# A change to a kernel

A Trainium2 kernel in raw Bass. Each change is traced through the code before it is run; then its result is given, and at the end why.

## The inputs

From the reference program:

~~~python
D_MODEL = 1024
BATCH = 1
SEQ = 256
DEPTH = 2
DEC_BATCH = 8
DEC_SEQ = 4
PAST_LEN = 2048
PAGE_SIZE = 128
HEAD_DIM = 64
ROT_DIM = HEAD_DIM // 4
ROPE_THETA = 500000.0
EPS = 1e-6
Q_BLOCK = 128
H_DSA = 4
D_DSA = H_DSA * HEAD_DIM
H_IDX = 8
D_IDX = 64
TOPK_MAX = 256
DIL_PATTERNS = ((128, 1), (512, 4), (2048, 16))
N_DIL_GROUPS = 3
H_PER_DIL = 2
H_DIL = H_PER_DIL * N_DIL_GROUPS
D_DIL = H_DIL * HEAD_DIM
H_SSD = 6
P_SSD = HEAD_DIM
D_SSD = H_SSD * P_SSD
G_SSD = 2
N_SSD = 128
CONV_W = 4
CONV_DIM = D_SSD + 2 * G_SSD * N_SSD
CHUNK = 128
D_MIX = D_DSA + D_DIL + D_SSD
SPLIT_SIZES = (D_DSA, D_DSA, D_DSA, D_DSA, H_IDX * D_IDX, D_IDX, H_IDX,
               D_DIL, D_DIL, D_DIL, D_DIL, D_SSD, CONV_DIM, H_SSD)
D_PROJ = 4 * D_DSA + H_IDX * D_IDX + D_IDX + H_IDX + 4 * D_DIL + D_SSD + CONV_DIM + H_SSD
kernel_name = 'hybrid_dsa_dilated_ssd_decode_step'
~~~

The reference program's inputs, by name, type and shape:

~~~text
x_prompt: float32 [1, 256, 1024]
x_sample: float32 [8, 4, 1024]
cache_dsa_kv: float32 [2, 160, 128, 2, 4, 64]
cache_dsa_kidx: float32 [2, 160, 128, 64]
cache_dil0: float32 [2, 8, 128, 2, 2, 64]
cache_dil1: float32 [2, 8, 512, 2, 2, 64]
cache_dil2: float32 [2, 8, 2048, 2, 2, 64]
state_conv: float32 [2, 8, 3, 896]
state_ssd: float32 [2, 8, 6, 64, 128]
page_table: int32 [8, 16]
final_norm_w: float32 [1024]
norm_w: float32 [2, 1024]
w_in: float32 [2, 1024, 4430]
w_out: float32 [2, 1024, 1024]
conv_w: float32 [2, 4, 896]
conv_b: float32 [2, 896]
dt_bias: float32 [2, 6]
a_log: float32 [2, 6]
d_skip: float32 [2, 6]
ssd_norm_w: float32 [2, 384]
~~~

## The kernel

This version passes the check below. Parts that the changes do not touch are left out, as marked.

~~~python
import itertools
from contextlib import ExitStack
import numpy as np
import concourse.bass as bass
from concourse import mybir
F32 = mybir.dt.float32
F16 = mybir.dt.float16
BF16 = mybir.dt.bfloat16
I32 = mybir.dt.int32
ALU = mybir.AluOpType
ACT = mybir.ActivationFunctionType
AX = mybir.AxisListType
P = 128
DEPTH = 2
D_MODEL = 1024
KT = D_MODEL // P
TP = 256
NB, NQ = 8, 4
TS = NB * NQ
T = TP + TS
NPG = 16
# ... lines 22 to 34 left out
QI, KI, MISC, QA, KA, QC, VA, KC, GA, VC, XBC, GC, ZZ = 0, 4, 5, 6, 8, 10, 13, 15, 18, 20, 23, 30, 33
NTILE = 36
# ... lines 37 to 40 left out
PSLOTS = 32
# ... lines 42 to 45 left out
YPAIR = 320
NGRP = 2 * NPG
EARLY = 9
RAW = 3
NPAIR = NGRP // 2
LATE = EARLY + NPAIR
# ... lines 52 to 55 left out
VALUES0 = 19
WVALUES0 = 22
# ... lines 58 to 85 left out
KVV0 = NGRP
# ... lines 87 to 96 left out
def bank_plan():
    uses = []
    def use(name, bank):
        uses.append((name, bank))
    def proj(i):
        use(f"proj{i}", i % 2)
# ... lines 103 to 114 left out
    for s in range(NPAIR):
# ... lines 116 to 124 left out
        proj(EARLY + s)
# ... lines 126 to 128 left out
    for n in range(NCOUNT):
        use(f"count{n}", 4)
# ... lines 131 to 137 stand in the diff
    use("ad", 6)
    use("dnt", 5)
# ... lines 140 to 147 stand in the diff
    use("dp", 4)
    use("dpn", 5)
# ... lines 150 to 153 left out
    use("do", 6)
    for qt in range(2):
        for name, bank in (("0a", 3), ("1a", 7), ("0b", 5), ("1b", 4)):
            use(f"pd{qt}{name}", bank)
        if qt == 0:
            use("lastj", 4)
# ... lines 160 to 174 stand in the diff
            use(f"y{h // 2}", (4, 0, 4)[h // 2])
    use("dot", 6)
# ... lines 177 to 204 left out
def build(nc, a):
    plan, _ = bank_plan()
    with ExitStack() as ctx:
        def sb(name, shape, dt=F32):
            return ctx.enter_context(nc.sbuf_tensor(name, shape, dt))
# ... lines 210 to 219 left out
        xn = sb("xn", [P, KT, T])
        rstd = sb("rstd", [P, T])
        w = sb("w", [P, 2, KT, 256])
        pt = sb("pt", [P, PSLOTS, T])
# ... lines 224 to 248 left out
        srow = sb("srow", [P, NPG * P + 4])
# ... lines 250 to 255 left out
        state = sb("state", [P, NB, 384])
# ... lines 257 to 264 left out
        drow = sb("drow", [P, 3, 132])
# ... lines 266 to 281 left out
        kidx += [srow[:, 1024 * n:1024 * n + 1024] for n in range(2)]
        xwb = pt[0:32, QA:QA + 11, :].rearrange("p a n -> p (a n)")[:, 0:NB * 384].rearrange("p (b n) -> p b n", b=NB)
        btok = sb("btok", [P, 3, 256])
# ... lines 285 to 290 stand in the diff
        yb = xn[:, 5:8, :]
        bank = [ctx.enter_context(nc.psum_tensor(f"bank{i}", [P, 512], F32)) for i in range(8)]
        S = {name: ctx.enter_context(nc.semaphore(name))
             for name in ("x_in0", "x_in1", "ptab_in", "pages_in", "rows_ready", "prm_in", "cst_in", "const_in", "ones_set", "zeroed", "qcz_zero", "act_chain", "dve_chain", "y_out", *PER)}
        def bank_of(use):
            return bank[plan[use][0]]
        def filled(use):
            return S[f"filled{plan[use][0]}"]
        def drained(use):
            return S[f"drained{plan[use][0]}"]
        def nth(layer, what, n=None):
            if n is None:
                what, n = f"filled{plan[what][0]}", plan[what][1] + 1
            return layer * PER[what] + n
        def before(layer, use):
            return layer * PER[f"filled{plan[use][0]}"] + plan[use][1]
# ... lines 307 to 309 left out
            def next(self):
                self.n += 1
                return self.semaphore
# ... lines 313 to 318 left out
        def prmc(L, name, i=0, rows=slice(0, P)):
            o = PR[name][0] + i
            return prm[rows, L, o:o + 1]
        def ptile(i, lo=0, hi=T, rows=slice(0, P)):
            return pt[rows, slot_of(i), lo:hi]
# ... lines 324 to 341 left out
        def _(sync):
# ... lines 343 to 346 left out
            def load_w(layer, item):
                sync.dma_start(w[:, item % 2, :, :].rearrange("p k n -> p (k n)"),
                               a["w"][bass.ds(layer, 1), item].rearrange("o p n -> (o p) n")).then_inc(S[f"w_in{item % 2}"], 16)
            def load_index(layer, at, qs=range(4)):
                for q in qs:
                    for r, page in enumerate(pages_loaded(mybir.EngineType.SP, NPG * at + 4 * q)):
                        j = 4 * q + r
                        sync.dma_start(kidx[at][half(j % 2), (j // 2) * P:(j // 2 + 1) * P],
                                       a["ki"][bass.ds(page + layer * N_POOL, 1)].rearrange("o p n -> (o p) n")).then_inc(S[f"kv_in{at}"], 16)
# ... lines 356 to 361 left out
            def load_dil(layer, item):
                sync.dma_start(dil[:, item % 2, :],
                               a["dil"][bass.ds(layer, 1), item].rearrange("o p n -> (o p) n")).then_inc(S[f"dil_in{item % 2}"], 16)
# ... lines 365 to 371 left out
            for L in range(DEPTH):
                def next_w(i):
                    use = f"proj{i}" if i < NTILE else f"out{i - NTILE}"
                    sync.wait_ge(filled(use), nth(L, use))
                    load_w(L, i // 2 + 2)
                def next_kv(item):
                    pair = item // 2
                    if item < KVV0 and pair % 4 == 3:
                        sync.wait_ge(filled(f"ks{pair // 4}"), nth(L, f"ks{pair // 4}"))
                    else:
                        used = pair + 1 - pair // 4 if item < KVV0 else NPAIR - 4 + item - KVV0 + 1
                        sync.wait_ge(S["kv_used"], nth(L, "kv_used", used))
                    load_kv(L, item + NKV)
                def next_dil(item):
                    if item == NB - 1:
                        sync.wait_ge(filled("dk"), nth(L, "dk"))
                    else:
                        sync.wait_ge(S["dil_used"], nth(L, "dil_used", item + 1 if item < NB else item))
                    load_dil(L, item + 2)
# ... lines 391 to 399 left out
                else:
                    for i in (1, 3, 5):
                        next_w(i)
# ... lines 403 to 408 left out
                next_w(7)
                for s in range(NPAIR):
                    next_kv(2 * s)
                    next_kv(2 * s + 1)
                    if WINDOW0 <= s < WINDOW0 + NB:
# ... lines 414 to 436 stand in the diff
                    load_dil(L + 1, 1)
                    sync.wait_ge(filled("so"), nth(L, "so"))
                    load_index(L + 1, 0)
                    next_w(NTILE + 1)
                    load_index(L + 1, 1)
                    next_w(NTILE + 3)
# ... lines 443 to 450 left out
            for n in range(2):
                sync.wait_ge(S["xn_ready"], DEPTH * PER["xn_ready"] + 4 * n + 4)
                sync.dma_start(a["y"][:, 4 * n:4 * n + 4, :], xn[:, 4 * n:4 * n + 4, :]).then_inc(S["y_out"], 16)
            sync.wait_ge(S["y_out"], 32)
        @block.gpsimd
        def _(pool):
            index_keys = a["ki"].rearrange("o p n -> (o p) n")
            def gather_index(layer, at):
                for n in range(NPG // 2):
                    c = (at - NKV) * (NPG // 2) + n
                    pool.indirect_dma_start(kidx[at][:, n * P:(n + 1) * P], None, index_keys,
                                            bass.IndirectOffsetOnAxis(ap=keyrow[:, layer, c:c + 1], axis=0)).then_inc(S[f"keys_in{at}"], 16)
# ... lines 463 to 469 left out
            for L in range(DEPTH):
                ly = bass.ds(L, 1)
                def keep_part(use):
                    n = next(kept)
                    of, b, part = bass.ds(n // 32, 1), n % 32 // 4, n % 4
                    pool.wait_ge(filled(use), nth(L, use))
                    step = (WINS[2] - NQ) * 64
                    pool.dma_start(a["keep2"][of, b, part * step:(part + 1) * step],
                                   a["buf2"][of, b, 4 * 256 + part * step:4 * 256 + (part + 1) * step]).then_inc(S["copied"], 16)
                    if part < 2:
                        pool.dma_start(a[f"keep{part}"][of, b], a[f"buf{part}"][of, b, 4 * 256:]).then_inc(S["copied"], 16)
                for i in ((7, 8, 12, 16, 20), (0, 1, 2, 3, 4, 5, 6, 8, 14, 20))[L]:
                    keep_part(f"proj{i}")
                pool.wait_ge(S["roped"], nth(L, "roped", len(ROPED)))
                pool.wait_ge(drained(f"proj{VC + 2}"), nth(L, f"proj{VC + 2}"))
# ... lines 485 to 491 stand in the diff
                keep_part("xs0")
                pool.wait_ge(S["xws_ready"], nth(L, "xws_ready", 1))
# ... lines 494 to 502 stand in the diff
                pool.wait_ge(S["hfin_ready"], nth(L, "hfin_ready", 1))
                pool.dma_start(a["p_ssd"][ly].rearrange("o p n -> (o p) n"), hfin[:, :]).then_inc(S["p_out"], 16)
                keep_part("out0")
                if L + 1 < DEPTH:
                    gather_index(L + 1, 5)
                keep_part("out1")
# ... lines 509 to 511 left out
                keep_part("out2")
# ... lines 513 to 517 left out
                pool.dma_start(a["s_ssd"][ly].rearrange("o p a n -> (o p) a n"), state[:, :, :]).then_inc(S["s_out"], 16)
# ... lines 519 to 522 left out
        def _(act):
# ... lines 524 to 533 left out
            def load_index(layer):
                for q in range(4):
                    for r, page in enumerate(pages_loaded(mybir.EngineType.Activation, 3 * NPG + 4 * q)):
                        j = 4 * q + r
                        act.dma_start(kidx[3][half(j % 2), (j // 2) * P:(j // 2 + 1) * P],
                                      a["ki"][bass.ds(page + layer * N_POOL, 1)].rearrange("o p n -> (o p) n")).then_inc(S["key3_in"], 16)
# ... lines 540 to 542 left out
            for L in range(DEPTH):
                chain = Chain(S["act_chain"])
                def evac(i):
                    act.wait_ge(filled(f"proj{i}"), nth(L, f"proj{i}"))
                    src = bank_of(f"proj{i}")
                    gate = GA <= i < VC or i >= GC
                    fn, use = ACT.Silu if gate else ACT.Copy, drained(f"proj{i}")
                    if i == XBC:
                        act.wait_ge(filled("pdots13"), nth(L, "pdots13"))
                    if i == MISC:
                        act.activation(misc[:, :], src[0:64, 0:T], fn).then_inc(use, 1)
                    elif XBC <= i < XBC + NXBC:
                        n = i - XBC
                        if n >= 2:
                            act.wait_ge(S["cin_used"], nth(L, "cin_used", n - 1))
                        seqs = cin[:, n % 2, 3 + TP:].rearrange("p (b j) -> p b j", j=7)
                        act.activation(cin[:, n % 2, 3:3 + TP], src[:, 0:TP], fn).then_inc(chain.next(), 1)
                        act.activation(seqs[:, :, 0:3], cst[:, L, n, :].rearrange("p (b j) -> p b j", j=3), fn).then_inc(chain.next(), 1)
                        act.activation(seqs[:, :, 3:7], src[:, TP:T].rearrange("p (b j) -> p b j", j=NQ), fn).then_inc(use, 1)
                    else:
                        act.activation(ptile(i), src[:, 0:T], fn).then_inc(use, 1)
                def conv_tanh(n):
                    act.wait_ge(S["cin_used"], nth(L, "cin_used", n + 1))
                    act.activation(ptile(XBC + n, 0, TP), cacc[:, n % 2, 0:TP], ACT.Tanh).then_inc(chain.next(), 1)
# ... lines 567 to 592 left out
                def tokens(name, tt, lo, hi):
                    r = slice(0, rows_of(tt))
                    act.wait_ge(filled(f"{name}{tt}"), nth(L, f"{name}{tt}"))
                    act.activation(vtok[r, tt, lo:hi], bank_of(f"{name}{tt}")[r, 0:hi - lo], ACT.Copy).then_inc(drained(f"{name}{tt}"), 1)
# ... lines 597 to 602 left out
                def prompt_turned(qt):
                    if qt == 1:
                        act.wait_ge(S["pv0_done"], nth(L, "pv0_done", 1))
                    for kt in range(qt + 1):
                        act.wait_ge(filled(f"pat{qt}{kt}"), nth(L, f"pat{qt}{kt}"))
                        act.activation(pst_a[kt].rearrange("p j n -> p (j n)"), bank_of(f"pat{qt}{kt}")[:, :], ACT.Copy).then_inc(drained(f"pat{qt}{kt}"), 1)
# ... lines 609 to 614 left out
                def dilated_turned(qt):
                    act.wait_ge(filled("pao" if qt == 0 else "pdo0"), nth(L, "pao" if qt == 0 else "pdo0"))
                    for g in range(3):
# ... lines 618 to 620 left out
                        act.activation(dst[:, :, 0:qt + 1, :], src[:, :, 0:qt + 1, :], ACT.Copy).then_inc(drained(f"pdt{qt}{g}"), 1)
# ... lines 622 to 657 left out
                act.activation(srow[:, :], srow[:, :], ACT.Exp, bias=st4[:, 1:2], accum_out=st4[:, 2:3]).then_inc(S["sexp"], 1)
                evac(LATE + 1)
                act.wait_ge(S["sdexp_in"], nth(L, "sdexp_in", 1))
                act.activation(drow[:, :, :], drow[:, :, :], ACT.Exp, bias=st4b[:, 1:2], accum_out=st4b[:, 2:3]).then_inc(S["sdexp"], 1)
                conv_tanh(1)
                prompt_exp(0)
                for jg in range(4):
                    act.wait_ge(filled(f"pt{jg}"), nth(L, f"pt{jg}"))
                    act.activation(sct[:, 4 * jg:4 * jg + 4, :].rearrange("p j n -> p (j n)"), bank_of(f"pt{jg}")[:, :],
                                   ACT.Copy).then_inc(drained(f"pt{jg}"), 1)
# ... lines 668 to 676 stand in the diff
                    act.activation(qcz[:, :].rearrange("p (g b q n) -> p g b q n", g=3, b=NB, n=QPITCH)[:, g, :, :, QCZ0:QCZ0 + 2],
                                   bank_of("dp")[:, g * P:(g + 1) * P].rearrange("p (q n) -> p q n", n=32)[:, :, 0:2 * NB].rearrange(
                                       "p q (b h) -> p b q h", h=2), ACT.Copy).then_inc(drained("dp") if g == 2 else chain.next(), 1)
                act.wait_ge(filled("dpn"), nth(L, "dpn"))
                act.activation(dsn[:, :, :].rearrange("p g n -> p (g n)"), bank_of("dpn")[0:32, 0:384], ACT.Copy).then_inc(drained("dpn"), 1)
                conv_tanh(3)
                prompt_exp(1)
                evac(LATE + 4)
                prompt_turned(1)
                conv_tanh(4)
                evac(LATE + 5)
                conv_tanh(5)
                dilated_exp(0)
# ... lines 690 to 712 stand in the diff
                    if h >= 2:
                        act.wait_ge(S["g_ready"], nth(L, "g_ready", h - 1))
                    act.wait_ge(S["lin"], nth(L, "lin", h + 1))
                    act.activation(ea[:, h % 2, :], src[:, 0:T], ACT.Exp).then_inc(S["ea_ready"], 1)
                    for c in range(2):
# ... lines 718 to 729 stand in the diff
                def group_root(n):
                    act.wait_ge(filled(f"gn{n}"), nth(L, f"gn{n}"))
# ... lines 732 to 749 left out
        def _(pe):
            pe.wait_ge(S["ones_set"], 1)
            def mm(out, lhsT, rhs, start=True, stop=True, **k):
                return pe.matmul(out, lhsT, rhs, start=start, stop=stop, skip_group_check=True, **k)
# ... lines 754 to 762 left out
            for L in range(DEPTH):
                def bit_count(n):
# ... lines 765 to 767 left out
                    mm(out[:, 0:1], segsum[:, 0:P], cnt[:, 0:1]).then_inc(filled(f"count{n}"), 1)
# ... lines 769 to 882 left out
                def prompt_values(qt):
                    for kt in range(qt + 1):
                        pe.wait_ge(drained(f"pat{qt}{kt}"), nth(L, f"pat{qt}{kt}"))
                    if qt == 0:
                        pe.wait_ge(drained("pao"), before(L, "pao"))
                    for hp in range(2):
                        for h2 in range(2):
                            for kt in range(qt + 1):
                                ins = mm(bank_of("pao")[half(h2), hp * 256 + qt * P:hp * 256 + (qt + 1) * P],
                                         vtok[:, kt, (2 * hp + h2) * 64:(2 * hp + h2 + 1) * 64],
                                         pst_a[kt][:, 2 * h2 + hp, :], start=(kt == 0), stop=(kt == qt))
                    if qt == 0:
                        ins.then_inc(S["pv0_done"], 1)
                    else:
                        ins.then_inc(filled("pao"), 1)
                def dilated_dots(qt):
                    nk = P * (qt + 1)
                    for h2 in range(2):
                        for name, gs in (("a", (0, 1)), ("b", (2,))):
                            pe.wait_ge(drained(f"pd{qt}{h2}{name}"), before(L, f"pd{qt}{h2}{name}"))
                            out = bank_of(f"pd{qt}{h2}{name}")
                            for g in gs:
                                ins = mm(out[:, (g % 2) * 256:(g % 2) * 256 + nk], ptile(QC + g, qt * P, (qt + 1) * P, half(h2)),
                                         ptile(KC + g, 0, nk, half(h2)))
                            ins.then_inc(filled(f"pd{qt}{h2}{name}"), 1)
# ... lines 908 to 917 left out
                def dilated_values(qt):
                    pe.wait_ge(drained(f"pdo{qt}"), before(L, f"pdo{qt}"))
                    out = bank_of(f"pdo{qt}")
                    for g in range(3):
                        pe.wait_ge(drained(f"pdt{qt}{g}"), nth(L, f"pdt{qt}{g}"))
                        for h2 in range(2):
                            for kt in range(qt + 1):
                                ins = mm(out[half(h2), g * P:(g + 1) * P],
                                         vtok[:, kt, 256 + g * P + 64 * h2:256 + g * P + 64 * h2 + 64],
                                         pst_c[g][:, 2 * h2 + kt, :], start=(kt == 0), stop=(kt == qt))
                    ins.then_inc(filled(f"pdo{qt}"), 1)
                def value_group(grp):
                    item = KVV0 + grp
                    slot = item % NKV
                    if grp % 8 == 0:
                        pe.wait_ge(drained(f"pt{grp // 8}"), nth(L, f"pt{grp // 8}"))
                    pe.wait_ge(S[f"kv_in{slot}"], nth(L, f"kv_in{slot}", kv_count(item)))
                    for r, (b, j) in enumerate(pages_of(item)):
                        rows = slice(32 * (b // 2), 32 * (b // 2) + 32)
                        ins = mm(bank_of("so")[rows, (b % 2) * 256:(b % 2 + 1) * 256], sct[:, j, rows],
                                 kv[:, slot, r * 256:(r + 1) * 256], start=False)
                    if grp < NGRP - 1:
                        ins.then_inc(S["kv_used"], 1)
                    else:
                        ins.then_inc(filled("so"), 1)
                def window_values(b):
                    if b == 0:
                        pe.wait_ge(drained("dp"), nth(L, "dp"))
                        pe.wait_ge(drained("dpn"), nth(L, "dpn"))
                        pe.wait_ge(drained("do"), before(L, "do"))
                        for g in range(3):
                            mm(bank_of("do")[:, g * P:(g + 1) * P], dsn[:, g, :], vtok[0:32, 2, 256 + g * P:256 + (g + 1) * P], start=(g == 0))
                    ins = windows(NB + b, bank_of("do"), qcz[:, :], False, False)
                    if b < NB - 1:
                        ins.then_inc(S["dil_used"], 1)
                    else:
                        ins.then_inc(filled("do"), 1)
# ... lines 955 to 1021 left out
                mm(out[:, 1:2], segsum[:, P:2 * P], cnt[:, 1:2]).then_inc(filled("ties"), 1)
                proj(LATE)
                pe.wait_ge(S["mask_ready"], nth(L, "mask_ready", 1))
                for c in range(4):
# ... lines 1026 to 1028 left out
                    mm(bank_of(f"msk{c}")[:, :], B("expand", rows), maskbf[rows, 0:512]).then_inc(filled(f"msk{c}"), 1)
                rows = slice(96, 128)
                pe.wait_ge(drained("msk4"), before(L, "msk4"))
                mm(bank_of("msk4")[:, 0:4], B("expand", rows), maskbf[rows, 512:516]).then_inc(filled("msk4"), 1)
# ... lines 1033 to 1045 left out
                for g in range(3):
                    ins = mm(bank_of("dnt")[:, g * 32:(g + 1) * 32], qcbd[:, g, :, :].rearrange("p q n -> p (q n)"),
                             ptile(KC + g, TP, T))
                ins.then_inc(filled("dnt"), 1)
                prompt_dots(0)
                proj(LATE + 2)
                pe.wait_ge(S["sprob"], nth(L, "sprob", 1))
                for jg in range(4):
                    pe.wait_ge(drained(f"pt{jg}"), before(L, f"pt{jg}"))
                    out = bank_of(f"pt{jg}")
                    for r in range(4):
                        j = 4 * jg + r
                        ins = turn(out[:, r * P:(r + 1) * P], srow[:, j * P:(j + 1) * P], P)
                    ins.then_inc(filled(f"pt{jg}"), 1)
# ... lines 1060 to 1081 stand in the diff
                    ins = turn(out[0:32, g * P:(g + 1) * P], dx[:, g, :], P)
# ... lines 1083 to 1099 stand in the diff
                pe.wait_ge(drained("lastj"), before(L, "lastj"))
                out = bank_of("lastj")
# ... lines 1102 to 1131 stand in the diff
                    for c in range(2):
# ... lines 1133 to 1166 stand in the diff
                        pe.wait_ge(drained(f"y{h // 2}"), before(L, f"y{h // 2}"))
                    y = bank_of(f"y{h // 2}")
                    for c in range(2):
                        mm(y[r, c * P:(c + 1) * P], xw[:, c, hs], lg[:, h % 2, c * P:(c + 1) * P], start=(c == 0))
                    mm(y[r, TP:T], xw[0:32, 2, hs], lg[0:32, h % 2, TP:T], start=False)
                    ins = mm(y[r, P:TP], h1[:, hs], cs[:, h % 2, 0:P], start=False)
                    if h % 2 == 0:
                        ins.then_inc(S["yh_used"], 1)
                    else:
                        for b in range(NB):
                            ins = mm(y[:, YPAIR + 2 * NQ * b:YPAIR + 2 * NQ * (b + 1)], state[:, b, (h - 1) * HEAD:(h + 1) * HEAD],
                                     cs[:, :, P + NQ * b:P + NQ * b + NQ], start=False)
# ... lines 1179 to 1186 stand in the diff
                    ins = turn(bank_of("dot")[:, g * P:(g + 1) * P], drow[:, g, 0:P], P)
                ins.then_inc(filled("dot"), 1)
                def state_sums(b):
# ... lines 1190 to 1192 left out
                    for g in range(2):
                        ins = mm(out[:, g * 192:(g + 1) * 192], btok[0:32, 2, g * P:(g + 1) * P], xwb[:, b, g * 192:(g + 1) * 192])
# ... lines 1195 to 1207 left out
                turn(bank_of("sot")[:, 0:P], srow[:, 512:512 + P], P).then_inc(filled("sot"), 1)
# ... lines 1209 to 1243 left out
        def _(dve):
# ... lines 1245 to 1256 left out
            def weighted(N, k):
                dve.tensor_scalar(xn[:, k, :], x[:, k, :], prmc(N, "nw", k), None, ALU.mult).then_inc(S["xn_ready"], 1)
# ... lines 1259 to 1262 left out
            for L in range(DEPTH):
                chain = Chain(S["dve_chain"])
                tt_, ts_, stt = dve.tensor_tensor, dve.tensor_scalar, dve.scalar_tensor_tensor
                def rope(n):
                    i = ROPED[n]
                    dve.wait_ge(drained(f"proj{i}"), nth(L, f"proj{i}"))
                    dve.stream_shuffle(out=tmp[:, :], in_=ptile(i), mask=PARTNER).then_inc(chain.next(), 1)
                    dve.wait_ge(S["dve_chain"], chain.n)
                    tt_(tmp[:, :], tmp[:, :], C("sin"), ALU.mult).then_inc(chain.next(), 1)
                    tt_(ptile(i), ptile(i), C("cos"), ALU.mult).then_inc(chain.next(), 1)
                    dve.wait_ge(S["dve_chain"], chain.n)
                    tt_(ptile(i), ptile(i), tmp[:, :], ALU.add).then_inc(S["roped"], 1)
                    dve.wait_ge(S["roped"], nth(L, "roped", n + 1))
                def conv(n):
                    dve.wait_ge(drained(f"proj{XBC + n}"), nth(L, f"proj{XBC + n}"))
# ... lines 1278 to 1336 left out
                def prompt_mask(qt):
# ... lines 1338 to 1341 left out
                    tt_(acc, acc, C("tri2", 256 - nk, 256), ALU.add).then_inc(chain.next(), 1)
# ... lines 1343 to 1430 left out
                def dilated_gated(qt):
                    dve.wait_ge(filled(f"pdo{qt}"), nth(L, f"pdo{qt}"))
                    dve.wait_ge(drained(f"proj{GC + 2}"), nth(L, f"proj{GC + 2}"))
                    gate = pt[:, gc:gc + 3, qt * P:(qt + 1) * P]
                    tt_(gate, bank_of(f"pdo{qt}")[:, 0:384].rearrange("p (g k) -> p g k", g=3), gate, ALU.mult).then_inc(drained(f"pdo{qt}"), 1)
# ... lines 1436 to 1457 left out
                for k in range(KT):
# ... lines 1459 to 1462 left out
                    tt_(xn[:, k, :], xn[:, k, :], rstd[:, :], ALU.mult).then_inc(S["xn_ready"], 1)
# ... lines 1464 to 1473 left out
                for g in range(2):
                    tt_(wi[:, g, :], src[:, 0:32], C("wimask", 32 * g, 32 * g + 32), ALU.mult).then_inc(chain.next(), 1)
# ... lines 1476 to 1491 left out
                tt_(sc[96:128, 512:516], bank_of("newsegs")[96:128, 0:4], C("newmask", rows=slice(96, 128)), ALU.add).then_inc(drained("newsegs"), 1)
# ... lines 1493 to 1552 left out
                tt_(lim[:, 1:2], lim[:, 0:1], src[:, 1:2], ALU.subtract).then_inc(drained("ties"), 1)
# ... lines 1554 to 1556 left out
                tt_(hit[:, :], hit[:, :], eqs[:, :], ALU.add).then_inc(chain.next(), 1)
# ... lines 1558 to 1560 left out
                for c in range(4):
# ... lines 1562 to 1564 left out
                    tt_(srow[:, c * 512:(c + 1) * 512], srow[:, c * 512:(c + 1) * 512], src[:, :], ALU.add).then_inc(drained(f"msk{c}"), 1)
                dve.wait_ge(filled("msk4"), nth(L, "msk4"))
                src = bank_of("msk4")
                tt_(srow[:, NPG * P:], srow[:, NPG * P:], src[:, 0:4], ALU.add).then_inc(drained("msk4"), 1)
                dve.wait_ge(drained("msk3"), nth(L, "msk3"))
                dve.wait_ge(drained("msk4"), nth(L, "msk4"))
                dve.tensor_reduce(st4[:, 0:1], srow[:, :], AX.X, ALU.max).then_inc(chain.next(), 1)
# ... lines 1572 to 1586 left out
                for g in range(3):
                    dve.tensor_reduce(drow[:, g, P:], dx[:, g, :].rearrange("p (b k) -> p k b", b=NB), AX.X, ALU.add).then_inc(chain.next(), 1)
                    dve.wait_ge(S["dve_chain"], chain.n)
                tt_(drow[:, :, P:], drow[:, :, P:], masks[:, :, P:], ALU.add).then_inc(chain.next(), 1)
                dve.wait_ge(S["dve_chain"], chain.n)
                dve.wait_ge(drained("dk"), nth(L, "dk"))
                dve.tensor_reduce(st4b[:, 0:1], drow[:, :, :], AX.XY, ALU.max).then_inc(chain.next(), 1)
# ... lines 1594 to 1599 left out
                ts_(srow[:, :], srow[:, :], st4[:, 3:4], None, ALU.mult).then_inc(S["sprob"], 1)
# ... lines 1601 to 1609 left out
                ts_(drow[:, :, :], drow[:, :, :], st4b[:, 3:4], None, ALU.mult).then_inc(chain.next(), 1)
# ... lines 1611 to 1630 left out
                tt_(dec[:, 0:2, :], src[:, 0:12].rearrange("p (t n) -> p t n", t=2), nacs[:, 0:2, :], ALU.add).then_inc(chain.next(), 1)
                tt_(dec[0:32, 2, :], src[0:32, 12:18], nacs[0:32, 2, :], ALU.add).then_inc(drained("lastj"), 1)
                dve.wait_ge(S["dve_chain"], chain.n)
# ... lines 1634 to 1642 stand in the diff
                    dve.wait_ge(filled(f"xs{tt}"), nth(L, f"xs{tt}"))
                    src = bank_of(f"xs{tt}")
                    tt_(xw[r, tt, :].rearrange("p (h n) -> p h n", h=6), src[r, 0:384].rearrange("p (h n) -> p h n", h=6),
# ... lines 1646 to 1648 left out
                for tt in range(3):
                    r = slice(0, rows_of(tt))
                    tt_(xws[r, tt, :].rearrange("p (h n) -> p h n", h=6), xw[r, tt, :].rearrange("p (h n) -> p h n", h=6),
# ... lines 1652 to 1659 stand in the diff
                            dve.wait_ge(S["yh_used"], nth(L, "yh_used", h // 2))
                        else:
                            dve.wait_ge(filled(f"y{(h - 2) // 2}"), nth(L, f"y{(h - 2) // 2}"))
                    dve.wait_ge(filled(f"bc{h}"), nth(L, f"bc{h}"))
                    src = bank_of(f"bc{h}")
                    tt_(lg[:, h % 2, 0:TP].rearrange("p (c i) -> p c i", c=2), src[:, 0:TP].rearrange("p (c i) -> p c i", c=2),
                           mid(C("trij"), 2), ALU.add).then_inc(chain.next(), 1)
                    tt_(lg[0:32, h % 2, TP:T], src[0:32, TP:T], C("trijs", rows=slice(0, 32)), ALU.add).then_inc(S["lin"], 1)
                    dve.wait_ge(S["ea_ready"], nth(L, "ea_ready", h + 1))
                    dve.tensor_copy(ebc[:, h, 0:2], ea[:, h % 2, 127:256:128]).then_inc(chain.next(), 1)
                    dve.tensor_copy(ebc[:, h, 2:10], ea[:, h % 2, TP + NQ - 1:T:NQ]).then_inc(drained(f"bc{h}"), 1)
                def g_mul(h):
                    g = h // 3
                    if h >= 2 and h % 2 == 0:
                        dve.wait_ge(filled(f"y{h // 2 - 1}"), nth(L, f"y{h // 2 - 1}"))
# ... lines 1675 to 1681 stand in the diff
                    src = bank_of(f"y{t}")
                    stt(out=yb[:, t, :], in0=ptile(XBC + t), scalar=prmc(L, "ds", t), in1=src[:, 0:T],
                             op0=ALU.mult, op1=ALU.add).then_inc(chain.next(), 1)
                    dve.wait_ge(S["dve_chain"], chain.n)
                    for r in range(2):
                        pair = src[half(r), YPAIR:YPAIR + 2 * TS].rearrange("p (b h q) -> p b h q", b=NB, h=2)[:, :, r, :]
                        sums = yb[half(r), t, TP:T].rearrange("p (b q) -> p b q", b=NB)
# ... lines 1689 to 1694 stand in the diff
                    dve.wait_ge(filled("dot"), nth(L, "dot"))
                    src = bank_of("dot")
                    for h2 in range(2):
                        gate = pt[half(h2), gc:gc + 3, TP:T].rearrange("p g (b q) -> p g q b", q=NQ)
                        tt_(gate, src[half(h2), 0:384].rearrange("p (g q n) -> p g q n", g=3, q=NQ)[:, :, :, h2:2 * NB:2], gate, ALU.mult).then_inc(drained("dot") if h2 else chain.next(), 1)
                def state_step(b):
                    tt_(state[:, b, :].rearrange("p (h n) -> p h n", h=6), state[:, b, :].rearrange("p (h n) -> p h n", h=6),
# ... lines 1702 to 1704 left out
                    tt_(state[:, b, :], state[:, b, :], bank_of(f"ss{b}")[:, 0:384], ALU.add).then_inc(drained(f"ss{b}"), 1)
# ... lines 1706 to 1725 left out
                dve.tensor_reduce(srow[:, 512:576], srow[:, 0:512].rearrange("p (e n) -> p n e", e=8), AX.X, ALU.add).then_inc(chain.next(), 1)
                dve.wait_ge(S["dve_chain"], chain.n)
                dve.tensor_copy(srow[:, 576:640], srow[:, 512:576]).then_inc(S["so_sel"], 1)
# ... lines 1729 to 1731 left out
                for hp in range(2):
                    for h2 in range(2):
                        rows = half(h2)
                        gate = ptile(GA + hp, TP, T, rows).rearrange("p (b q) -> p b q", q=NQ)
                        tt_(gate, src[rows, 0:P].rearrange("p (b n) -> p b n", b=NB)[:, :, hp * 8 + h2 * 4:hp * 8 + h2 * 4 + 4], gate, ALU.mult).then_inc(drained("sot") if (hp, h2) == (1, 1) else chain.next(), 1)
# ... lines 1737 to 1745 left out
                dve.wait_ge(drained("st1"), nth(L, "st1"))
                tt_(hfin[:, :], hfin[:, :], h1[:, :], ALU.add).then_inc(S["hfin_ready"], 1)
                for m in range(KT):
                    dve.wait_ge(filled(f"out{m}"), nth(L, f"out{m}"))
                    src = bank_of(f"out{m}")
                    tt_(x[:, m, :], x[:, m, :], src[:, 0:T], ALU.add).then_inc(drained(f"out{m}"), 1)
# ... lines 1752 to 1762 left out
                dve.sem_clear(S["dve_chain"])
# ... lines 1764 to 1839 left out
def laid_out(v):
# ... lines 1841 to 1863 left out
    ssd = v["state_ssd"].transpose(0, 4, 1, 2, 3).reshape(DEPTH, P, NB, 384)
# ... lines 1865 to 1914 left out
~~~

## The check

Each version is built for the chip and then run in the instruction-level simulator with its race detector on. The run must end, and the outputs must be finite and agree with the reference within bounds. A version can fail by a data race, a semaphore race, a deadlock, NaN or inf, wrong values, a read of memory that it has not written, or a refusal by the build. The simulator fills memory that was never written with NaN and refuses most reads of bytes that still belong to an earlier tile.

## Change 1, to the kernel above

~~~diff
--- before.py
+++ after.py
@@ -131,7 +131,7 @@
     use("ties", 4)
     for c in range(5):
         use(f"msk{c}", (3, 5, 7, 3, 5)[c])
-    for i in range(LATE, NTILE):
+    for i in range(LATE, GC + 2):
         proj(i)
     for tt in range(3):
         use(f"vc{tt}", (4, 6, 4)[tt])
@@ -140,8 +140,8 @@
     use("pa00", 3)
     use("pa01", 7)
     for jg in range(4):
-        use(f"pt{jg}", (4, 6, 5, 4)[jg])
-    use("pn", 6)
+        use(f"pt{jg}", (4, 6, 5, 3)[jg])
+    use("pn", 7)
     use("pat00", 5)
     use("so", 2)
     use("pao", 6)
@@ -160,15 +160,19 @@
         for g in range(3):
             use(f"pdt{qt}{g}", (3, 7, 5)[g])
         if qt == 0:
-            use("pdo0", 4)
+            use("pdo0", 1)
+            proj(GC + 2)
     use("pdo1", 3)
     for tt in range(3):
         use(f"xs{tt}", (5, 7, 5)[tt])
         use(f"bt{tt}", 4)
     use("cb", 7)
     use("cbs", 1)
-    use("st0", 5)
-    use("st1", 4)
+    proj(ZZ)
+    use("st0", 4)
+    use("st1", 1)
+    proj(ZZ + 1)
+    proj(ZZ + 2)
     for h in range(6):
         use(f"bc{h}", (3, 5)[h % 2])
         if h % 2 == 0:
@@ -285,6 +289,7 @@
         ebc = sb("ebc", [P, 6, 10])
         ea = sb("ea", [P, 2, T])
         cs = sb("cs", [P, 2, 160])
+        cbsb = sb("cbsb", [32, 64])
         lg = cacc[:, :, 0:T]
         h1 = iacc[:, :, :].rearrange("p a n -> p (a n)")[:, 0:384]
         hfin = sc[:, 0:384]
@@ -414,23 +419,38 @@
                         next_dil(s - WINDOW0)
                     if (EARLY + s) % 2 == 1:
                         next_w(EARLY + s)
-                for s in range(NPAIR, NTILE - EARLY):
-                    if (EARLY + s) % 2 == 1:
-                        next_w(EARLY + s)
-                    if s >= VALUES0:
-                        next_kv(KVV0 + 2 * (s - VALUES0))
-                        next_kv(KVV0 + 2 * (s - VALUES0) + 1)
-                    if s >= WVALUES0:
-                        next_dil(NB + s - WVALUES0)
-                    if EARLY + s == LATE:
-                        if L:
-                            sync.wait_ge(S["s_out"], nth(L - 1, "s_out", 16))
-                        sync.dma_start(state[:, :, :], a["ssd"][bass.ds(L, 1)].rearrange("o p a n -> (o p) a n")).then_inc(S["state_in"], 16)
-                for n in range(6):
-                    next_kv(KVV0 + 16 + 2 * n)
-                    next_kv(KVV0 + 17 + 2 * n)
-                    if n == 0:
-                        next_dil(NB + 5)
+                def next_values(pair):
+                    next_kv(KVV0 + 2 * pair)
+                    next_kv(KVV0 + 2 * pair + 1)
+                next_w(LATE)
+                if L:
+                    sync.wait_ge(S["s_out"], nth(L - 1, "s_out", 16))
+                sync.dma_start(state[:, :, :], a["ssd"][bass.ds(L, 1)].rearrange("o p a n -> (o p) a n")).then_inc(S["state_in"], 16)
+                next_w(LATE + 2)
+                next_values(0)
+                next_w(LATE + 4)
+                next_values(1)
+                next_values(2)
+                next_values(3)
+                next_w(LATE + 6)
+                next_values(4)
+                next_dil(NB)
+                next_values(5)
+                next_dil(NB + 1)
+                next_values(6)
+                next_dil(NB + 2)
+                next_values(7)
+                next_dil(NB + 3)
+                next_w(LATE + 8)
+                next_values(8)
+                next_dil(NB + 4)
+                next_values(9)
+                next_dil(NB + 5)
+                next_values(10)
+                next_values(11)
+                next_w(LATE + 10)
+                next_values(12)
+                next_values(13)
                 if L + 1 < DEPTH:
                     sync.wait_ge(filled("do"), nth(L, "do"))
                     load_dil(L + 1, 0)
@@ -485,7 +505,7 @@
                 for lo, hi, o in ((KI, KI + 1, 0), (KA, KA + 2, 1), (VA, VA + 2, 3), (KC, KC + 3, 5), (VC, VC + 3, 8)):
                     pool.dma_start(a["feat"][ly, :, o:o + hi - lo, :].rearrange("o p a n -> (o p) a n"),
                                    pt[:, lo:hi, :]).then_inc(S["feat_out"], 16)
-                for i in ((25, 26, 27, 28, 28, 29, 29, 30, 30, 31, 31, 32, 32, 33, 33, 34, 34), (25, 26, 27, 28, 29, 30, 31, 32, 33, 34, 34))[L]:
+                for i in ((25, 26, 27, 28, 28, 29, 29, 30, 30, 31, 31, 32, 32), (25, 26, 27, 28, 29, 30, 31, 32))[L]:
                     keep_part(f"proj{i}")
                 pool.wait_ge(S["conved"], nth(L, "conved", NXBC))
                 pool.dma_start(a["tails"][ly].rearrange("o p a n -> (o p) a n"), tails[:, :, :]).then_inc(S["tail_out"], 16)
@@ -494,9 +514,8 @@
                 for b in range(NB):
                     pool.tensor_scalar(xwb[:, b, :], xws[0:32, 2, :], C("bm", b, b + 1, slice(0, 32)), None,
                                            ALU.mult).then_inc(S["xwb_ready"], 1)
-                keep_part("st1")
-                keep_part("bc1")
-                keep_part("bc3")
+                for use in ("st0", "st1", "bc2", "bc3", "proj34", "bc4", "bc5")[L:]:
+                    keep_part(use)
                 keep_part("so")
                 if L + 1 < DEPTH:
                     gather_index(L + 1, 4)
@@ -668,9 +687,9 @@
                 act.wait_ge(filled("pn"), nth(L, "pn"))
                 act.activation(pns[:, :], bank_of("pn")[0:32, 0:P], ACT.Copy).then_inc(drained("pn"), 1)
                 evac(LATE + 2)
-                prompt_turned(0)
                 conv_tanh(2)
                 evac(LATE + 3)
+                prompt_turned(0)
                 act.wait_ge(filled("dp"), nth(L, "dp"))
                 act.wait_ge(filled("dk"), nth(L, "dk"))
                 for g in range(3):
@@ -690,23 +709,18 @@
                 evac(LATE + 6)
                 dilated_turned(0)
                 conv_tanh(6)
-                evac(LATE + 7)
                 act.wait_ge(S["adt_ready"], nth(L, "adt_ready", 1))
                 act.activation(dec[:, 0:2, :], dec[:, 0:2, :], ACT.Exp).then_inc(chain.next(), 1)
                 act.activation(dec[0:32, 2, :], dec[0:32, 2, :], ACT.Exp).then_inc(S["dec_ready"], 1)
                 dilated_exp(1)
-                evac(LATE + 8)
+                evac(LATE + 7)
                 dilated_turned(1)
-                evac(LATE + 9)
                 for tt in range(3):
                     r = slice(0, rows_of(tt))
                     act.wait_ge(filled(f"bt{tt}"), nth(L, f"bt{tt}"))
                     act.activation(btok[r, tt, :], bank_of(f"bt{tt}")[r, 0:256], ACT.Copy).then_inc(drained(f"bt{tt}"), 1)
-                evac(LATE + 10)
-                act.wait_ge(filled("st0"), nth(L, "st0"))
-                act.activation(h1[:, :], bank_of("st0")[:, 0:384], ACT.Copy).then_inc(drained("st0"), 1)
-                act.wait_ge(filled("st1"), nth(L, "st1"))
-                act.activation(hfin[:, :], bank_of("st1")[:, 0:384], ACT.Copy).then_inc(drained("st1"), 1)
+                act.wait_ge(filled("cbs"), nth(L, "cbs"))
+                act.activation(cbsb[:, :], bank_of("cbs")[0:32, 0:64], ACT.Copy).then_inc(drained("cbs"), 1)
                 def ssd_exp(h):
                     act.wait_ge(filled(f"bc{h}"), nth(L, f"bc{h}"))
                     src = bank_of(f"bc{h}")
@@ -718,12 +732,22 @@
                         act.activation(lg[:, h % 2, c * P:(c + 1) * P], lg[:, h % 2, c * P:(c + 1) * P], ACT.Exp,
                                           bias=nacs[:, c, h:h + 1]).then_inc(chain.next(), 1)
                     act.activation(lg[0:32, h % 2, TP:T], lg[0:32, h % 2, TP:T], ACT.Exp, bias=nacs[0:32, 2, h:h + 1]).then_inc(S["lexp"], 1)
-                for h in range(6):
-                    ssd_exp(h)
-                    if h == 3:
-                        act.wait_ge(filled("do"), nth(L, "do"))
-                        act.activation(drow[:, :, 0:P], bank_of("do")[:, 0:384].rearrange("p (g k) -> p g k", g=3),
-                                       ACT.Copy).then_inc(drained("do"), 1)
+                ssd_exp(0)
+                ssd_exp(1)
+                evac(LATE + 8)
+                act.wait_ge(filled("st0"), nth(L, "st0"))
+                act.activation(h1[:, :], bank_of("st0")[:, 0:384], ACT.Copy).then_inc(drained("st0"), 1)
+                act.wait_ge(filled("st1"), nth(L, "st1"))
+                act.activation(hfin[:, :], bank_of("st1")[:, 0:384], ACT.Copy).then_inc(drained("st1"), 1)
+                ssd_exp(2)
+                ssd_exp(3)
+                evac(LATE + 9)
+                ssd_exp(4)
+                act.wait_ge(filled("do"), nth(L, "do"))
+                act.activation(drow[:, :, 0:P], bank_of("do")[:, 0:384].rearrange("p (g k) -> p g k", g=3),
+                               ACT.Copy).then_inc(drained("do"), 1)
+                ssd_exp(5)
+                evac(LATE + 10)
                 def y_square(t):
                     act.wait_ge(S["y_ready"], nth(L, "y_ready", t + 1))
                     act.activation(reluf[:, t * T:(t + 1) * T], yb[:, t, :], ACT.Square).then_inc(S["ysq"], 1)
@@ -1060,22 +1084,24 @@
                 pe.wait_ge(S["px_ready"], nth(L, "px_ready", 1))
                 pe.wait_ge(drained("pn"), before(L, "pn"))
                 turn(bank_of("pn")[0:32, 0:P], xn4[:, :], P).then_inc(filled("pn"), 1)
+                def value_pair(pair):
+                    value_group(2 * pair)
+                    value_group(2 * pair + 1)
+                proj(LATE + 3)
                 prompt_turn(0)
-                proj(LATE + 3)
                 pe.wait_ge(drained("pn"), nth(L, "pn"))
                 pe.wait_ge(drained("vc2"), nth(L, "vc2"))
                 pe.wait_ge(drained("so"), before(L, "so"))
                 for n in range(2):
                     mm(bank_of("so")[:, n * 256:(n + 1) * 256], pns[:, :], vtok[0:32, 2, 0:256], start=(n == 0))
-                value_group(0)
-                value_group(1)
-                prompt_values(0)
+                value_pair(0)
                 pe.wait_ge(S["sdprob"], nth(L, "sdprob", 1))
                 pe.wait_ge(drained("dp"), before(L, "dp"))
                 out = bank_of("dp")
                 for g in range(3):
                     ins = turn(out[:, g * P:(g + 1) * P], drow[:, g, 0:P], P)
                 ins.then_inc(filled("dp"), 1)
+                prompt_values(0)
                 pe.wait_ge(drained("dpn"), before(L, "dpn"))
                 out = bank_of("dpn")
                 for g in range(3):
@@ -1083,17 +1109,15 @@
                 ins.then_inc(filled("dpn"), 1)
                 prompt_dots(1)
                 proj(LATE + 4)
-                value_group(2)
-                value_group(3)
+                value_pair(1)
+                value_pair(2)
                 prompt_turn(1)
                 proj(LATE + 5)
-                value_group(4)
-                value_group(5)
+                value_pair(3)
                 prompt_values(1)
                 dilated_dots(0)
                 proj(LATE + 6)
-                value_group(6)
-                value_group(7)
+                value_pair(4)
                 window_values(0)
                 dilated_turn(0)
                 pe.wait_ge(drained("ad"), nth(L, "ad"))
@@ -1102,30 +1126,26 @@
                 for c in range(2):
                     mm(out[:, 6 * c:6 * c + 6], C("lastp"), adt[:, c, 0:6])
                 mm(out[0:32, 12:18], C("last", rows=slice(0, 32)), adt[0:32, 2, 0:6]).then_inc(filled("lastj"), 1)
+                value_pair(5)
+                window_values(1)
+                dilated_values(0)
+                dilated_dots(1)
                 proj(LATE + 7)
-                value_group(8)
-                value_group(9)
-                dilated_values(0)
-                window_values(1)
-                dilated_dots(1)
-                proj(LATE + 8)
-                value_group(10)
-                value_group(11)
+                value_pair(6)
                 window_values(2)
                 dilated_turn(1)
-                proj(LATE + 9)
-                value_group(12)
-                value_group(13)
+                value_pair(7)
                 window_values(3)
                 dilated_values(1)
                 pe.wait_ge(S["conved"], nth(L, "conved", 7))
                 for tt in range(3):
                     token_rows("xs", tt, XBC, 3)
                     token_rows("bt", tt, XBC + 3, 2)
-                proj(LATE + 10)
-                value_group(14)
-                value_group(15)
-                window_values(4)
+                pe.wait_ge(drained("cbs"), before(L, "cbs"))
+                out = bank_of("cbs")
+                for g in range(2):
+                    ins = mm(out[0:32, g * 32:g * 32 + 32], ptile(XBC + 3 + g, TP, T), ptile(XBC + 5 + g, TP, T))
+                ins.then_inc(filled("cbs"), 1)
                 pe.wait_ge(drained("cb"), before(L, "cb"))
                 out = bank_of("cb")
                 for g in range(2):
@@ -1133,34 +1153,16 @@
                         ins = mm(out[:, g * 256 + c * P:g * 256 + (c + 1) * P], ptile(XBC + 3 + g, c * P, (c + 1) * P),
                                  ptile(XBC + 5 + g, c * P, (c + 1) * P))
                 ins.then_inc(filled("cb"), 1)
-                pe.wait_ge(drained("cbs"), before(L, "cbs"))
-                out = bank_of("cbs")
-                for g in range(2):
-                    ins = mm(out[0:32, g * 32:g * 32 + 32], ptile(XBC + 3 + g, TP, T), ptile(XBC + 5 + g, TP, T))
-                ins.then_inc(filled("cbs"), 1)
                 def bc(h):
                     pe.wait_ge(drained(f"bc{h}"), before(L, f"bc{h}"))
                     mm(bank_of(f"bc{h}")[:, 0:T], C("ident", h, h + 1, slice(0, 6)).to_broadcast([6, P]), ad[0:6, :]).then_inc(filled(f"bc{h}"), 1)
-                pe.wait_ge(S["xws_ready"], nth(L, "xws_ready", 1))
-                pe.wait_ge(drained("bt2"), nth(L, "bt2"))
-                for c in range(2):
+                def state_part(c):
                     pe.wait_ge(drained(f"st{c}"), before(L, f"st{c}"))
                     out = bank_of(f"st{c}")
                     for g in range(2):
                         ins = mm(out[:, g * 192:(g + 1) * 192], btok[:, c, g * P:(g + 1) * P], xws[:, c, g * 192:(g + 1) * 192])
                     ins.then_inc(filled(f"st{c}"), 1)
-                bc(0)
-                bc(1)
-                value_group(16)
-                value_group(17)
-                window_values(5)
-                pe.wait_ge(drained("st0"), nth(L, "st0"))
-                pe.wait_ge(S["state_in"], nth(L, "state_in", 16))
-                for h in range(6):
-                    value_group(18 + 2 * h)
-                    value_group(19 + 2 * h)
-                    if h < 2:
-                        window_values(6 + h)
+                def head(h):
                     r, hs = half(h % 2), slice(h * 64, h * 64 + 64)
                     pe.wait_ge(S["g_ready"], nth(L, "g_ready", h + 1))
                     if h % 2 == 0:
@@ -1179,8 +1181,35 @@
                         ins.then_inc(filled(f"y{h // 2}"), 1)
                     if h + 2 < 6:
                         bc(h + 2)
-                value_group(30)
-                value_group(31)
+                bc(0)
+                bc(1)
+                proj(LATE + 8)
+                pe.wait_ge(S["xws_ready"], nth(L, "xws_ready", 1))
+                pe.wait_ge(drained("bt2"), nth(L, "bt2"))
+                state_part(0)
+                value_pair(8)
+                window_values(4)
+                state_part(1)
+                pe.wait_ge(drained("st0"), nth(L, "st0"))
+                pe.wait_ge(S["state_in"], nth(L, "state_in", 16))
+                head(0)
+                value_pair(9)
+                window_values(5)
+                head(1)
+                proj(LATE + 9)
+                value_pair(10)
+                window_values(6)
+                head(2)
+                value_pair(11)
+                window_values(7)
+                head(3)
+                proj(LATE + 10)
+                value_pair(12)
+                head(4)
+                value_pair(13)
+                head(5)
+                value_pair(14)
+                value_pair(15)
                 pe.wait_ge(drained("do"), nth(L, "do"))
                 pe.wait_ge(drained("dot"), before(L, "dot"))
                 for g in range(3):
@@ -1634,9 +1663,9 @@
                 dve.wait_ge(drained("lastj"), nth(L, "lastj"))
                 dve.memset(lim[:, 0:1], 0.0).then_inc(S["adt_ready"], 1)
                 conv_out(6)
-                dilated_gated(0)
                 dilated_scores(1)
                 dilated_probs(1)
+                dilated_gated(0)
                 dilated_gated(1)
                 for tt in range(3):
                     r = slice(0, rows_of(tt))
@@ -1652,8 +1681,7 @@
                            each(dec[r, tt, :], 64), ALU.mult).then_inc(S["xws_ready"] if tt == 2 else chain.next(), 1)
                 dve.wait_ge(filled("cb"), nth(L, "cb"))
                 cb = bank_of("cb")
-                dve.wait_ge(filled("cbs"), nth(L, "cbs"))
-                cbs = bank_of("cbs")
+                dve.wait_ge(drained("cbs"), nth(L, "cbs"))
                 def lin(h):
                     if h >= 2:
                         if h % 2 == 0:
@@ -1675,7 +1703,7 @@
                     tt_(cs[:, h % 2, :], ea[:, h % 2, P:T], ptile(XBC + 5 + g, P, T), ALU.mult).then_inc(chain.next(), 1)
                     dve.wait_ge(S["lexp"], nth(L, "lexp", h + 1))
                     tt_(lg[:, h % 2, 0:TP], lg[:, h % 2, 0:TP], cb[:, g * 256:(g + 1) * 256], ALU.mult).then_inc(drained("cb") if h == 5 else chain.next(), 1)
-                    tt_(lg[0:32, h % 2, TP:T], lg[0:32, h % 2, TP:T], cbs[0:32, g * 32:g * 32 + 32], ALU.mult).then_inc(drained("cbs") if h == 5 else chain.next(), 1)
+                    tt_(lg[0:32, h % 2, TP:T], lg[0:32, h % 2, TP:T], cbsb[:, g * 32:g * 32 + 32], ALU.mult).then_inc(chain.next(), 1)
                     dve.memset(lim[:, 0:1], 0.0).then_inc(S["g_ready"], 1)
                 def y_out(t):
                     dve.wait_ge(filled(f"y{t}"), nth(L, f"y{t}"))
@@ -1689,6 +1717,7 @@
                         tt_(sums, sums, pair, ALU.add).then_inc(drained(f"y{t}") if r else chain.next(), 1)
                     dve.wait_ge(S["dve_chain"], chain.n)
                     dve.wait_ge(drained(f"y{t}"), nth(L, f"y{t}"))
+                    dve.wait_ge(drained(f"proj{ZZ + t}"), nth(L, f"proj{ZZ + t}"))
                     tt_(yb[:, t, :], yb[:, t, :], ptile(ZZ + t), ALU.mult).then_inc(S["y_ready"], 1)
                     dve.wait_ge(S["y_ready"], nth(L, "y_ready", t + 1))
                 def windows_out():
~~~

### Trace

1. Hunks in order.
- Plan: proj25..31 stay in the late run; pt3 goes to bank 3 and pn to bank 7; pdo0 moves to bank 1; proj32 follows pdo0; proj33 follows `cbs`; st0 takes bank 4, st1 bank 1, and proj34/35 follow them.
- New SBUF `cbsb` [32, 64].
- SP: the load loops become an explicit list of `next_w`, `next_values`, `next_dil`.
- Pool: the `keep_part` lists change.
- ACT: prompt_turned(0) moves after evac(28); evac(32) moves after dilated_exp(1); a new copy fills `cbsb`; evac(33), (34), (35) and the st0/st1 copies go among the `ssd_exp` calls.
- PE: the same reordering; proj33 after bc(1), proj34 after head(1), proj35 after head(3).
- DVE: dilated_gated(0) moves after dilated_probs(1); `cbsb` replaces bank 1; y_out waits for `drained(proj{ZZ+t})`.

2. Plan order against PE order. Bank 0: proj30, proj32, proj34, y1; PE issues proj34 after head(1) and y1 starts in head(2). Bank 1: proj31, pdo0, cbs, proj33, st1, proj35; PE issues them in that order. Bank 4: pt0, dp, pd01b, lastj, pd11b, bt0..2, st0, y0, y2, also in order. For bank 3, pt3 follows pa00, and for bank 7, pn follows pa01. ACT runs prompt_exp(0) before the pt copies, so emptying the pa banks cannot depend on those copies. No fault in the printed entries; the banks in lines 150-153 are left out.

3. SP weights. `load_w(L, i // 2 + 2)`: i=25 loads item 14, 27 loads 15, 29 loads 16 (proj32/33), 31 loads 17 (proj34/35), 33 loads 18, 35 loads 19. Every odd tile appears once.

4. SP values. `next_values(0)` to `next_values(13)` each appear once. next_kv(32) waits kv_used 13, and each later item waits for the matching value group. next_dil(8) waits dil_used 8, which window_values(0) supplies after seven key windows; next_dil(13) loads item 15 for window 7. SP list: w25, w27, v0, w29, v1-v3, w31, v4, d8, v5, d9, v6, d10, v7, d11, w33, v8, d12, v9, d13, v10, v11, w35, v12, v13. PE reaches these events in the same order, so no SP wait sits ahead of a load that PE needs first.

5. Pool counts. Layer 0 was 17+3=20 and is now 13+7=20. Layer 1 was 11+3=14 and is now 8+6=14. The `kept` numbering is unchanged. The waits are on `filled` events that PE reaches without needing Pool's later work.

6. Can ACT and DVE deadlock around proj32? dilated_gated(0) waits `drained(proj32)`; ACT gives that after dilated_exp(1), which needs dilated_scores(1). DVE now runs scores(1) before gated(0), so that cycle is absent. PE's cbs waits for pdo0 drained by gated(0), which follows proj32. This closes. For evac(28) ahead of prompt_turned(0), the wait is cin_used 4, from conv(3) on DVE; the DVE place of conv(3) is left out.

7. Can the SSD section deadlock? ACT: ssd_exp(0), (1), evac(33), st0, st1. PE: bc(0), bc(1), proj33, st0, v8, window 4, st1, head(0). st1 needs evac(33), which needs ssd_exp(1), which needs `lin` 2; lin(0) and lin(1) have no wait on a head. ssd_exp(3) needs bc3 and filled y0, both from head(1); evac(34) follows, and head(2) waits for it through bank 0. ssd_exp(4) needs lin(4), met by yh_used 2 in head(2). "do" is filled by window 7 before head(3). ssd_exp(5) needs head(3). No cycle in the printed lines.

8. `cbsb`: ACT reads bank 1, rows 0:32, columns 0:64, which are the two matmul outputs of 32 columns each, after `filled("cbs")`. DVE waits `drained("cbs")` before its reads. Both inputs of the multiply start at partition 0 in SBUF. The writer and the order are present. The addition is 256 bytes per partition and the total cannot be formed.

9. y_out and ZZ. The new `dve.wait_ge(drained(f"proj{ZZ + t}"), ...)` stands before the multiply by ptile(ZZ + t). evac(33) precedes y0's use, evac(34) precedes ssd_exp(4), and evac(35) follows ssd_exp(5), before y2 is gated. The gate tile is covered.

10. What else do the delayed projections read? The projections contract D_MODEL over KT = 8 tiles with the normalised activations `xn = sb("xn", [P, KT, T])`. The body of `proj` is left out, but `xn_ready` and the `xn` shape identify that operand. The kernel also has `yb = xn[:, 5:8, :]`, so y_out(t) writes k-tile 5+t of the projection input. Before the change, proj35 stood ahead of cb, bc(0) and every head, so any wait on a filled y bank ordered every read of xn before the yb writes.

11. Now y_out(0) begins `dve.wait_ge(filled(f"y{t}"), ...)` and then `stt(out=yb[:, t, :], ...)`. y0 is filled by head(1). PE order afterwards is head(1), proj34, head(2), head(3), proj35, head(4). proj34 and proj35 both read xn[:, 5, :] after the event that releases the write. The new ZZ wait comes after the `stt` and, for t=0, names only proj33.

12. Could the unprinted call site of y_out(0) put it after proj35? head(4) starts y2 in bank 4 with `pe.wait_ge(drained(f"y{h // 2}"), before(...))`, the previous bank-4 use being y0, whose drain comes inside y_out(0). So y_out(0) must finish before head(4). Between proj35 and head(4) PE issues only value_pair(12), which signals kv_used. The DVE waits that can precede it are filled bc4 and bc5 (heads 2 and 3), yh_used 2 (head 2), filled y1 (head 3), ea_ready and lexp; ACT's part in these, up to ssd_exp(5), precedes evac(35). None of them shows proj35 complete. The only printed DVE wait that does is in y_out(2), and it too is after a yb write.

13. Consequence: DVE's write of xn[:, 5, :] and PE's read of the same bytes in proj35 have no order. The Trainium skill's architecture page says engines run in parallel and meet only through semaphores, calling unsynced access to the same memory a real hazard. In timing, the values may also come out wrong: y_out(0) has to run for head(4), and proj35 may read y in place of the normalised input. y_out(1), released by head(3), likewise writes xn[:, 6, :] just before or during proj35.

14. Ranking. The missing order between yb and the late projections is in both layers and on every schedule, since it is a missing wait. Wrong gate values for ZZ+2 are a follow-on. Counts, loads, banks and `cbsb` hold up in the printed lines. The forecast is a data race on xn[:, 5:8, :], reported before any value comparison.

Verdict before the run: it fails with a data race (chance of passing: 5 in 100).

### Result

The version failed with a data race.

~~~text
RaceCondition: Single-core race (core 0)
WRITE(xn) without proper synchronization with prior op READ(xn) which is PE instruction #995, but this WRITE is only synchronized with PE instructions through #989.
Prior Instruction I-8056 :  PE Matmult out=[dt.float32@bank0_set:[[512, 128], [1, 288]]] in=[dt.float32@xn_set+1440:[[2304, 128], [1, 288]], dt.float32@w_set+3328:[[4096, 128], [1, 128]]] start_tensor_calc=False stop_tensor_calc=False tile_size=(128, 128) tile_position=(0, 0) 
Current Instruction I-10860 : DVE TensorScalarPtr wait:S[filled4]>=49 out=[dt.float32@xn_set+1440:[[2304, 128], [1, 288]]] in=[dt.float32@pt_set+864:[[9216, 128], [1, 288]], dt.float32@prm_set+43:[[102, 128], [1, 1]], dt.float32@bank4_set:[[512, 128], [1, 288]]] op0=AluOpType.mult reverse0=False op1=AluOpType.add reverse1=False apply_transpose=False is_tensor_scalar_addr=False is_scalar_tensor_tensor=True is_tensor_tensor_scan=False negate_second_output=False  update:S[dve_chain]++1
~~~

## Trying a fix

Steps 10 to 13 found it: DVE's write at `xn_set+1440` is y_out(0)'s `stt`, and PE #995, into bank0, is proj34's k-tile 5, beyond #989. Both late projections must precede head(1), which fills y0; a DVE wait for proj35 could block g_mul(3), which head(3) needs.

~~~diff
--- before.py
+++ after.py
@@ -1196,6 +1196,7 @@
                 value_pair(9)
                 window_values(5)
+                proj(LATE + 9)
+                proj(LATE + 10)
                 head(1)
-                proj(LATE + 9)
                 value_pair(10)
                 window_values(6)
@@ -1204,5 +1205,4 @@
                 window_values(7)
                 head(3)
-                proj(LATE + 10)
                 value_pair(12)
                 head(4)
~~~

With proj34 and proj35 ahead of head(1), the wait for filled y0 orders every projection read of `xn` before any `yb` write. Bank orders stay proj34, y1 and st1, proj35. The new wait on st1's drain needs only ssd_exp(0), ssd_exp(1) and proj33, all reachable after head(0)'s inputs. Both weights come with the load after proj31. The remaining risk is a second fault in a left-out line, such as a `pt` slot. Chance of passing: 82 in 100.

The patched version passed the check.

The run confirms, in the simulator only as the patched version was not run on a chip, that filling y0 after both projections closes the race. It cures the fault but gives up the late places behind head(1) and head(3). "Both late projections must precede head(1)" is too strong: a separate buffer for `yb`, if space allows, would also serve. The objection about g_mul(3) guesses at y_out(0)'s left-out call site. The wait on st1's drain also needs st0 and st1 to be filled, which PE issues before head(0).

## Why change 1 failed

Before the change `proj(LATE + 10)` stood ahead of every head, so the fill of y0 implied that all projection reads of xn were done.

The rule, from the message and the Trainium skill's architecture overview, is that engines run in parallel, so a write needs a semaphore behind another engine's earlier reads of its bytes. A chip could be harmed too: proj34 or proj35 could multiply y values instead of activations (not run).

The trace in hindsight. The forecast was right. Steps 10 and 11 decided it. The message's pair is proj34; step 13 put its weight on proj35, for which no run shows a report.

Step 12 is false in "The only printed DVE wait that does is in y_out(2), and it too is after a yb write": y_out(2) opens with the wait on filled y2, which head(5) raises after proj35, before the `stt`.

Step 14's "data race on xn[:, 5:8, :]" is therefore too wide: xn[:, 7, :] is ordered. Tile 5 is exposed, as the message reports. Tile 6 is exposed only if y_out(1) comes before every DVE wait that shows proj35 complete; its call site is left out, so step 13's "just before or during proj35" for xn[:, 6, :] is not shown by the printed lines. Step 10 rested on the left-out body of `proj`; the message confirms that it reads xn. The passing run of the patched version settles the doubts on banks, loads and `cbsb` for the simulator, with proj34 and proj35 in their earlier places.

To carry over. When reads of a buffer are moved later, look up every alias of that buffer and check that each later write through an alias is ordered after the last moved read, by a wait on that read's completion or on an event that follows it.
